# A change to a kernel

A Trainium2 kernel in raw Bass. Each change is traced through the code before it is run; then its result is given, and at the end why.

## The inputs

From the reference program:

~~~python
D_MODEL = 1024
BATCH = 1
SEQ = 1024
DEPTH = 2
DEC_BATCH = 8
DEC_SEQ = 8
PAST_LEN = 8192
PAGE_SIZE = 128
EPS = 1e-6
A_HEADS = 4
A_DK = 128
A_DV = 128
A_CONV = 4
A_CHUNK = 64
B_HEADS = 8
B_N = 64
B_LORA_W = 64
B_LORA_A = 64
B_GN_EPS = 64e-5
B_DECAY_SCALE = math.exp(-0.5)
C_HEADS = 8
C_DQK = 64
C_DV = 128
C_CHUNK = 64
C_GATE_CAP = 15.0
A_KEY = A_HEADS * A_DK
A_VAL = A_HEADS * A_DV
A_QKV = 2 * A_KEY + A_VAL
B_W = B_HEADS * B_N
C_QK = C_HEADS * C_DQK
C_V = C_HEADS * C_DV
A_COLS = A_QKV + A_VAL + 2 * A_HEADS
B_COLS = 4 * B_W + B_LORA_W + B_LORA_A
P0 = A_COLS + B_COLS
MIX0 = A_VAL + B_W
P1 = 2 * C_QK + 3 * C_V + 2 * C_HEADS
MIX1 = C_V
kernel_name = 'hybrid_gdn_rwkv7_mlstm_decode_step'
_drawn_inputs = setup_inputs
def setup_inputs(seed: int = 0) -> dict:
    key = jax.random.key(seed)
    ks = jax.random.split(key, 32)
    f32 = jnp.float32
    nrm = lambda i, shape, scale: scale * jax.random.normal(ks[i], shape, f32)
    dt = jnp.exp(jax.random.uniform(ks[14], (A_HEADS,), f32, math.log(1e-3), math.log(1e-1)))
    return {
        'x_prompt': nrm(0, (BATCH, SEQ, D_MODEL), 1.0),
        'x_sample': nrm(1, (DEC_BATCH, DEC_SEQ, D_MODEL), 1.0),
        'state_gdn_conv': nrm(2, (DEC_BATCH, A_CONV - 1, A_QKV), 1.0),
        'state_gdn': nrm(3, (DEC_BATCH, A_HEADS, A_DK, A_DV), 0.5),
        'state_rwkv_shift': nrm(4, (DEC_BATCH, D_MODEL), 1.0),
        'state_rwkv': nrm(5, (DEC_BATCH, B_HEADS, B_N, B_N), 0.3),
        'state_mlstm_c': nrm(6, (DEC_BATCH, C_HEADS, C_DQK, C_DV), 0.3),
        'state_mlstm_n': nrm(7, (DEC_BATCH, C_HEADS, C_DQK), 0.3),
        'state_mlstm_m': nrm(8, (DEC_BATCH, C_HEADS), 0.5),
        'norm0_w': 1.0 + nrm(9, (D_MODEL,), 0.02),
        'w_in0': nrm(10, (D_MODEL, P0), D_MODEL ** -0.5),
        'w_out0': nrm(11, (MIX0, D_MODEL), MIX0 ** -0.5),
        'gdn_conv_w': nrm(12, (A_CONV, A_QKV), A_CONV ** -0.5),
        'gdn_a_log': jnp.log(jax.random.uniform(ks[13], (A_HEADS,), f32, 1.0, 16.0)),
        'gdn_dt_bias': dt + jnp.log(-jnp.expm1(-dt)),
        'gdn_norm_w': 1.0 + nrm(15, (A_DV,), 0.02),
        'rwkv_mu': jax.random.uniform(ks[16], (B_COLS,), f32, 0.0, 1.0),
        'rwkv_w0': nrm(17, (B_W,), 0.5),
        'rwkv_w2': nrm(18, (B_LORA_W, B_W), 0.5 * B_LORA_W ** -0.5),
        'rwkv_a0': nrm(19, (B_W,), 0.1),
        'rwkv_a2': nrm(20, (B_LORA_A, B_W), 0.5 * B_LORA_A ** -0.5),
        'rwkv_k_k': 0.85 + nrm(21, (B_W,), 0.05),
        'rwkv_k_a': 1.0 + nrm(22, (B_W,), 0.05),
        'rwkv_r_k': nrm(23, (B_HEADS, B_N), 0.1),
        'rwkv_ln_w': 1.0 + nrm(24, (B_W,), 0.02),
        'rwkv_ln_b': nrm(25, (B_W,), 0.01),
        'norm1_w': 1.0 + nrm(26, (D_MODEL,), 0.02),
        'w_in1': nrm(27, (D_MODEL, P1), D_MODEL ** -0.5),
        'w_out1': nrm(28, (MIX1, D_MODEL), MIX1 ** -0.5),
        'mlstm_b_i': nrm(29, (C_HEADS,), 0.1),
        'mlstm_b_f': jnp.linspace(3.0, 6.0, C_HEADS, dtype=f32) + nrm(30, (C_HEADS,), 0.1),
        'norm_f_w': 1.0 + nrm(31, (D_MODEL,), 0.02),
    }
def setup_inputs(seed=0):
    import zlib
    import numpy as np
    out = dict(_drawn_inputs(seed))
    spreads = {}
    factors = {}
    for name, (base, spread) in spreads.items():
        noise = np.random.default_rng([zlib.crc32(name.encode()), seed]).standard_normal(out[name].shape)
        drawn = base * np.exp(spread * noise) if base else spread * noise
        out[name] = __import__('jax').numpy.asarray(drawn.astype(out[name].dtype))
    for name, factor in factors.items():
        out[name] = (out[name] * factor).astype(out[name].dtype)
    return out
~~~

## The kernel

This version passes the check below. Parts that the changes do not touch are left out, as marked.

~~~python
import math
from contextlib import ExitStack
import concourse.bass as bass
from concourse import mybir
F32 = mybir.dt.float32
F32R = mybir.dt.float32r
ALU = mybir.AluOpType
ACT = mybir.ActivationFunctionType
AX_X = mybir.AxisListType.X
P = 128
D = 1024
KT = D // P
SEQ = 1024
TILES = SEQ // P
DB, DS = 8, 8
SR = DB * DS
TOK = SEQ + SR
XC = TOK + DB
XW = (TILES + 1) * P
# ... lines 20 to 28 left out
CH, CQK, CV = 8, 64, 128
CAP = 15.0
# ... lines 31 to 33 left out
THIRDS = ((0, 364), (364, 364), (728, TOK - 728))
# ... lines 35 to 58 left out
def products(pe, out, w, x, first, last):
    pe.matmul(out, w[0], x[0], start=first, stop=False)
    pe.matmul(out, w[0], x[1], start=False, stop=False)
    return pe.matmul(out, w[1], x[0], start=False, stop=last)
# ... lines 63 to 65 left out
def phase_norm(nc, K, x_prompt, x_sample, shift, norm_w, p_shift, s_shift, w_in0, conv_w, conv_state, a_log, dt_bias):
    with ExitStack() as ctx:
        sb = lambda n, s: ctx.enter_context(nc.sbuf_tensor(n, s, F32))
        ev = Events(nc, ctx, "n_")
# ... lines 70 to 75 left out
        w_in, ssq, mean, rstd, norm, turned, high, low, shifts, consts, tmp, prev_rows, next_in = [ev(n) for n in (
# ... lines 77 to 79 left out
        with nc.Block() as block:
            @block.sync
            def _(sp):
# ... lines 83 to 103 left out
            def _(pool):
# ... lines 105 to 154 left out
            def _(act):
# ... lines 156 to 174 left out
            def _(dve):
# ... lines 176 to 208 left out
            def _(pe):
# ... lines 210 to 227 left out
def w_block(w, col, n):
    return w.rearrange("(kt p) c -> p kt c", p=P)[:, :, bass.ds(col, n)]
# ... lines 230 to 234 left out
def phase_gdn_in(nc, K, w_in, S, p_conv, s_conv, lora):
    with ExitStack() as ctx:
        sb = lambda n, s: ctx.enter_context(nc.sbuf_tensor("a_" + n, s, F32))
        sem = Events(nc, ctx, "a_")
        W, WP, wg, gp, rows = K.W, K.WP, K.wg, K.gp, K.rows
        parts = lambda n, s: [ctx.enter_context(nc.sbuf_tensor(f"a_{n}{h}", s, F32R)) for h in "hl"]
        wgp = ctx.enter_context(nc.sbuf_tensor("a_wgp", [P, KT, 4 * AH], F32R))
        gT = sb("gt", [4 * AH, XW])
        both = sb("both", [4 * AH, 2 * AH])
# ... lines 244 to 259 left out
        bank = K.bank
        w_ld = [sem(f"w_ld{m}") for m in range(4)]
        proj = [sem(f"proj{m}") for m in range(4)]
        evac = [sem(f"evac{m}") for m in range(3)]
# ... lines 264 to 272 left out
        high = [sem(f"high{m}") for m in range(4)]
        low = [sem(f"low{m}") for m in range(4)]
        z_t, z_kept, z_last = sem("z_t"), sem("z_kept"), sem("z_last")
        g_high, g_low, g_rows = sem("g_high"), sem("g_low"), sem("g_rows")
        next_p = sem("next_p")
        halo, tailed, tails_t, tails_kept, tails_out, par, pre_t, pre_k, gates, gate_a, gate_v, padded, dseq, pseq = [sem(n) for n in (
# ... lines 279 to 284 left out
        with nc.Block() as block:
            @block.sync
            def _(sp):
# ... lines 288 to 293 left out
                def load(m, j):
                    sp.wait_ge(low[m], j + 1)
                    alone(sp, K)
                    last = isinstance(j, int) and j == AH - 1
                    at = ACOLS + (4 if m == 0 else m) * BW if last else m * AKEY + (j + 1) * P
                    sp.dma_start(W[m][:, :, :], w_block(w_in, at, P)).then_inc(w_ld[m], 16)
# ... lines 300 to 331 left out
            def _(pool):
# ... lines 333 to 373 left out
            def _(act):
# ... lines 375 to 430 left out
                def body(j, more):
# ... lines 432 to 456 left out
                    for m in range(2):
                        act.wait_ge(logn[m], 3 * (j + 1))
                        act.activation(T[m][:, :], T[m][:, :], ACT.Exp, scale=-0.5,
                                       bias=-0.5 * math.log(P) if m == 0 else 0.0).then_inc(rs[m], 1)
# ... lines 461 to 469 left out
            def _(dve):
# ... lines 471 to 535 left out
            def _(pe):
# ... lines 537 to 642 left out
def phase_rwkv_in(nc, K, w_in, w2, a2, S):
    with ExitStack() as ctx:
        sb = lambda n, s: ctx.enter_context(nc.sbuf_tensor("b_" + n, s, F32))
        sem = Events(nc, ctx, "b_")
        W, WP, lora, par_rows, mu_rows = K.W, K.WP, K.lora, K.par_rows[64:84, :], K.par_rows[96:113, :]
        U = [sb(f"u{m}", [P, 1 + SEQ]) for m in range(4)]
        US = [sb(f"us{m}", [P, DB, 1 + DS]) for m in range(4)]
        X = [sb(f"x{m}", [P, TOK]) for m in range(4)]
# ... lines 651 to 655 left out
        bank = K.bank
        w_ld = [sem(f"w_ld{m}") for m in range(4)]
        proj = [sem(f"proj{m}") for m in range(4)]
        evac = [sem(f"evac{m}") for m in range(4)]
# ... lines 660 to 662 left out
        high = [sem(f"high{m}") for m in range(4)]
# ... lines 664 to 675 left out
        with nc.Block() as block:
            @block.sync
            def _(sp):
# ... lines 679 to 701 left out
            def _(pool):
# ... lines 703 to 720 left out
            def _(act):
# ... lines 722 to 745 left out
                def body(j, more):
# ... lines 747 to 770 left out
                    for g, (c, n) in enumerate(GROUPS):
                        src = bank[6 + g][:, 0:n] if g < 2 else bank[2][:, SUM:SUM + n]
                        act.activation(E3[:, c:c + n], src, ACT.Ln, bias=EPS).then_inc(ssq_free, 1)
                    act.wait_ge(ssq_free, 3 * (j + 1))
                    act.activation(E3[:, :], E3[:, :], ACT.Exp, scale=-0.5).then_inc(rs, 1)
                    act.wait_ge(gc, j + 1)
                    act.activation(E1[:, :], G[:, :], ACT.Exp).then_inc(expo, 1)
                    act.wait_ge(gsub, j + 1)
                    act.wait_ge(stored[1], 16 * j)
                    act.activation(E2[:, :], lw[:, :], ACT.Exp).then_inc(expo, 1)
                    act.wait_ge(kk_ready, j + 1)
                    act.activation(E3[:, :], G[:, :], ACT.Exp, scale=-1.0).then_inc(expo, 1)
                    act.activation(K.rw_in[:, bass.ds(j, 1), :], K.rw_mid[:, bass.ds(j, 1), :], ACT.Exp).then_inc(ends, 1)
                    act.activation(K.rw_out[:, bass.ds(j, 1), 0:TILES], G[:, P - 1:SEQ:P], ACT.Exp).then_inc(ends, 1)
                    act.activation(K.rw_out[:, bass.ds(j, 1), TILES:TILES + DB], G[:, SEQ + DS - 1:TOK:DS], ACT.Exp).then_inc(ends, 1)
# ... lines 786 to 789 left out
                act.activation(E1[:, :], X[3][:, :], ACT.Tanh, scale=0.5).then_inc(gt, 1)
            @block.vector
            def _(dve):
# ... lines 793 to 804 left out
                def blend(m, dst, col, n):
                    dve.wait_ge(evac[m], n)
# ... lines 807 to 820 left out
                def body(j, more):
# ... lines 822 to 834 left out
                    dve.tensor_tensor(lw[:, :], G[:, :], lw[:, :], ALU.subtract).then_inc(gsub, 1)
# ... lines 836 to 858 left out
                    dve.tensor_tensor(X[0][:, :], X[0][:, :], E1[:, :], ALU.mult).then_inc(outs[0], 1)
# ... lines 860 to 867 left out
                    dve.tensor_tensor(X[1][:, :], X[1][:, :], E3[:, :], ALU.mult).then_inc(outs[3], 1)
# ... lines 869 to 879 left out
            def _(pe):
                pe.transpose(bank[7][:, 0:17], mu_rows, K.ident[96:113, 96:113]).then_inc(turned, 1)
                pe.transpose(bank[6][:, 32:52], par_rows, K.ident[64:84, 64:84]).then_inc(turned, 1)
                def project(m, k, before_last, before_second=None):
                    b0 = 3 * (m % 2)
                    if not isinstance(k, int) or k > 0:
                        pe.wait_ge(high[m], k)
                        pe.wait_ge(low[m], k)
                    for g, (c, n) in enumerate(THIRDS):
                        if isinstance(k, int) and k == 1 and m == 0:
                            pe.wait_ge(evac[0], g + 1)
# ... lines 891 to 900 left out
                def gate(half, j):
# ... lines 902 to 905 left out
                    mm.then_inc(gate_mm, 1)
# ... lines 907 to 912 left out
                def squares(i):
                    pe.wait_ge(sq, i + 1)
                    pe.wait_ge(gate_t, 6 * i + 6)
                    pe.wait_ge(evac[2], 3 * i + 3)
# ... lines 917 to 922 left out
                def body(j, more):
# ... lines 924 to 931 left out
                    pe.wait_ge(evac[2], 3 * j)
                    project(0, j + 1, read_squares, (lambda: squares(j - 1)) if later else None)
                    pe.wait_ge(ssq_free, 3 * j)
                    if later:
                        pe.wait_ge(evac[1], 3 * j)
                        pe.wait_ge(lora_in, 32 * j)
                    else:
                        pe.wait_ge(lo_a, 1)
                        pe.wait_ge(par_kept, 2)
                        pe.wait_ge(evac[1], 3)
# ... lines 942 to 944 left out
                    pe.wait_ge(evac[0], 3 * j + 6)
# ... lines 946 to 949 left out
                    pe.wait_ge(evac[1], 3 * j + 3)
# ... lines 951 to 957 left out
                pe.wait_ge(evac[1], 3 * NP)
                project(3, 0, read_a, lambda: squares(NP - 1))
                pe.wait_ge(evac[2], 3 * NP)
# ... lines 961 to 966 stand in the diff
INV_OPS = 17
def phase_mix0(nc, K, rows, w_out, norm_w, gdn_norm, ln_w, ln_b, x_prompt, x_sample, gdn0, rwkv0, S,
               p_gdn, p_rwkv, s_gdn, s_rwkv):
    with ExitStack() as ctx:
        sb = lambda n, s: ctx.enter_context(nc.sbuf_tensor("c_" + n, s, F32))
        ev = Events(nc, ctx, "c_")
        bank = K.bank
# ... lines 974 to 983 left out
        SCs = [sb(f"sc{b}", [P, UNITS, 4, P]) for b in range(2)]
# ... lines 985 to 1025 left out
        def sync_program(sp, part):
# ... lines 1027 to 1050 left out
            def load_x(c, T):
                x = x_prompt[0, c:c + T, :] if T == P else x_sample.rearrange("b t d -> (b t) d")
                sp.dma_start(XR[0:T, :], x).then_inc(ev("ld_x"), 16)
            def gather(i, quads):
                n = i + 1
                sp.wait_ge(ev("nt"), n)
                sp.wait_ge(ev("sc"), 8 * n)
# ... lines 1058 to 1093 left out
            sp.wait_ge(ev("g_st"), 48)
            load_gates(0, P)
            for t, v in ((nw, norm_w), (gnw, gdn_norm), (lnw, ln_w), (lnb, ln_b)):
# ... lines 1097 to 1103 stand in the diff
                sp.wait_ge(ev("z5"), n)
                load_qk(t * P, size(t))
# ... lines 1106 to 1111 stand in the diff
                    sp.wait_ge(ev("stored"), 16 * (i - 1))
                    load_x((i - 1) * P, P)
                    keep_xn(i - 2, P)
# ... lines 1115 to 1243 left out
        def act_program(act, part):
# ... lines 1245 to 1259 left out
            def gates(t, T):
                n = t + 1
                act.wait_ge(ev("gcol_mm"), n)
                act.activation(g[0:T, :], bank[at(1, t)][0:T, 0:AH], ACT.Copy).then_inc(ev("g"), 1)
                act.wait_ge(ev("wr"), t)
                act.activation(eg[0:T, :], bank[at(1, t)][0:T, 0:AH], ACT.Exp).then_inc(ev("eg"), 1)
                act.wait_ge(ev("dm"), n)
                act.activation(dec[0:T, :, 0:T], dec[0:T, :, 0:T], ACT.Exp).then_inc(ev("dec"), 1)
                act.wait_ge(ev("qg"), t)
                act.activation(eGB[:, :, 0:T], v4(at(0, t), P, T), ACT.Exp).then_inc(ev("egb"), 1)
                act.wait_ge(ev("state_a"), max(t - 1, 0))
                act.activation(ege[t % 2][:, :], v4(at(0, t), P, T)[:, :, T - 1], ACT.Exp).then_inc(ev("ege"), 1)
# ... lines 1272 to 1277 left out
            def values(t, T):
# ... lines 1279 to 1281 left out
                act.activation(Br[0:T, :], bank[4][0:T, :], ACT.Copy, scale=-1.0).then_inc(ev("br"), 1)
# ... lines 1283 to 1290 left out
                act.activation(Gr[0:T, :], bank[7][0:T, :], ACT.Copy, scale=0.5).then_inc(ev("gr"), 1)
# ... lines 1292 to 1317 left out
            def column(q):
                n, b, c, w = third(q)
                x, u, col = GX[n % 2], GU[n % 2], slice(13 + n, 14 + n)
                act.wait_ge(ev("g_mm"), q)
                if n == 2:
                    act.wait_ge(ev("g_st"), 16)
                w = min(w, SEQ - c)
                act.activation(x[:, c:c + w], bank[b][:, 0:w], ACT.Copy, scale=K.omus[:, col])
                ins = act.activation(u[:, 1 + c:1 + c + w], bank[b][:, 0:w], ACT.Copy, scale=K.mus[:, col])
                if q % 3 == 2:
                    new = bank[b][:, w:w + SR].rearrange("p (b t) -> p b t", b=DB)
                    act.activation(sample(x), new, ACT.Copy, scale=K.omus[:, col])
                    act.wait_ge(ev("g_col"), q)
                    act.activation(sample(u, 1)[:, :, 1:DS], new[:, :, 0:DS - 1], ACT.Copy, scale=K.mus[:, col])
                    ins = act.activation(sample(u, 1)[:, :, 0], bank[b][:, w + SR:w + SR + DB], ACT.Copy, scale=K.mus[:, col])
                ins.then_inc(ev("g_col"), 1)
# ... lines 1334 to 1424 left out
        def dve_program(dve, part):
# ... lines 1426 to 1624 left out
            def gate_mix(n):
                dve.wait_ge(ev("g_col"), 3 * n + 3)
# ... lines 1627 to 1774 left out
            dve.tensor_tensor(OR[0:SR, AKEY:D], OR[0:SR, AKEY:D], gw[0:SR, :], ALU.mult).then_inc(ev("ob2"), 1)
# ... lines 1776 to 1795 left out
        def pe_program(pe, part):
            def end_rows(f, T, banks):
                pe.wait_ge(ev("oa"), f + 1)
                pe.wait_ge(ev("ob"), f + 1)
                for c in range(KT):
                    mm = pe.transpose(v4(banks[c // 4], P, T)[:, c % 4, :], OR[0:T, c * P:(c + 1) * P], K.ident[0:T, 0:T])
                mm.then_inc(ev("ot_mm"), 1)
# ... lines 1803 to 1809 stand in the diff
                                   start=(kt == 0), stop=(kt == KT - 1))
                if kts[-1] == KT - 1:
                    mm.then_inc(ev("prj"), 1)
            def end_norm(f, T):
                pe.wait_ge(ev("xn1"), f + 1)
                for c in range(KT):
                    mm = pe.transpose(v4(c // 4, P, T)[:, c % 4, :], xn[0:T, c * P:(c + 1) * P], K.ident[0:T, 0:T])
                mm.then_inc(ev("nt_mm"), 1)
            def gates(t, T):
                caus = K.causal if T == P else K.causal_s
                pe.wait_ge(ev("xk"), max(t - 2, 0))
                if t == 1:
                    pe.wait_ge(ev("gr"), 1)
                for h in range(AH):
                    mm = pe.matmul(v4(at(0, t), P, T)[:, h, :], K.logd[0:T, t, h:h + 1].broadcast_to([T, P]), caus[0:T, 0:T], start=True, stop=True)
                mm.then_inc(ev("gB"), 1)
                pe.matmul(bank[at(1, t)][0:T, 0:AH], caus[0:T, 0:T], K.logd[0:T, t, :], start=True, stop=True).then_inc(ev("gcol_mm"), 1)
# ... lines 1827 to 1834 left out
            def score(t, T, h):
# ... lines 1836 to 1840 left out
                if h in (2, 3) or t == 0 and h > 3:
                    pe.wait_ge(ev("sc"), 8 * t + h - 1)
# ... lines 1843 to 1859 left out
            def rows_a(t, T):
                pe.wait_ge(ev("ld_v"), 16 * (t + 1))
                pe.wait_ge(ev("sc"), 8 * t + 8)
# ... lines 1863 to 1866 left out
            def rows_b(t, T):
                pe.wait_ge(ev("state_a"), t)
                pe.wait_ge(ev("tt1"), t)
                for j in range(NP):
                    pe.transpose(v4(4, T)[:, j, :], RB[:, 0, j, 0:T], K.ident[:, :])
                    mm = pe.transpose(v4(5, T)[:, j, :], RB[:, 1, j, 0:T], K.ident[:, :])
                mm.then_inc(ev("rows_b"), 1)
            def rows_vg(t, T):
# ... lines 1875 to 1881 left out
                for j in range(NP):
                    mm = pe.transpose(v4(6, T)[:, j, :], VG[:, 0, j, 0:T], K.ident[:, :])
                    if t:
                        mm = pe.transpose(v4(7, T)[:, j, :], VG[:, 1, j, 0:T], K.ident[:, :])
                mm.then_inc(ev("rows_vg"), 1)
            def rows_g():
                pe.wait_ge(ev("ld_gg"), 16)
# ... lines 1889 to 1902 stand in the diff
                pe.wait_ge(ev("ld_x5"), 16 * n)
                pe.wait_ge(ev("vr_b"), n)
# ... lines 1905 to 1992 left out
            def out_rest(i):
                sc = SCs[i % 2]
# ... lines 1995 to 1997 left out
                for h in range(BH):
                    c = slice(64 * h, 64 * h + 64)
                    pe.matmul(bank[7][:, c], sc[:, AH + h, 2, :], Vr[:, c], start=False, stop=False, skip_group_check=True)
                    mm = pe.matmul(bank[7][:, c], sc[:, AH + h, 0, :], SA[:, c], start=False, stop=(h == BH - 1), skip_group_check=True)
                mm.then_inc(ev("out_b"), 1)
            def update(i):
# ... lines 2004 to 2006 left out
                pe.wait_ge(ev("sc"), 8 * (n + 1) - 4)
# ... lines 2008 to 2010 left out
                for j in range(NP):
                    c = slice(j * P, (j + 1) * P)
# ... lines 2013 to 2016 left out
            if part == 0:
                pe.wait_ge(ev("init"), 4)
                pe.sem_inc(ev("g_mm"), 2)
                gate_column(3)
# ... lines 2021 to 2035 stand in the diff
                join4_y(i)
                ks(i)
# ... lines 2038 to 2052 left out
                gates(t, T)
# ... lines 2054 to 2060 left out
                if i >= 1:
                    pe.wait_ge(ev("sc"), 8 * t + 6)
                    end_rows(i - 1, P, (0, 1))
                rows_a(t, T)
# ... lines 2065 to 2071 stand in the diff
            pe.wait_ge(ev("krr"), TILES + 1)
            for j in range(NP):
                mm = pe.transpose(v4(4)[:, j, :], Tt[:, j, :], K.ident[:, :])
# ... lines 2075 to 2081 left out
            def over_pairs(k, banks, last):
                j = k % 4
                c = slice(64 * j, 64 * j + 64)
                pe.wait_ge(ev("q1"), k + 1)
                for b in range(DB):
                    for e, r in enumerate((lo, hi)):
# ... lines 2088 to 2116 left out
            def update_b(p):
# ... lines 2118 to 2120 left out
                _, sa, v = PICK[p % 2]
# ... lines 2122 to 2128 left out
            sc = SCs[TILES % 2]
# ... lines 2130 to 2186 left out
        with nc.Block() as block:
            @block.sync
            def _(sp):
                sync_program(sp, 0)
            @block.gpsimd
            def _(pool):
                pool_program(pool, 0)
            @block.scalar
            def _(act):
                act_program(act, 0)
            @block.vector
            def _(dve):
                dve_program(dve, 0)
            @block.tensor
            def _(pe):
# ... lines 2202 to 2206 left out
        wo = sb("wo", [P, KT, D])
# ... lines 2208 to 2243 left out
        PICK = [(Wr, RH, sqb),
                (XF[:, 0:4, :], *(XF[:, u:u + 4, :].rearrange("p h c -> p (h c)") for u in (4, 8)))]
        with nc.Block() as block:
            @block.sync
            def _(sp):
                sync_program(sp, 1)
            @block.gpsimd
            def _(pool):
                pool_program(pool, 1)
            @block.scalar
            def _(act):
                act_program(act, 1)
            @block.vector
            def _(dve):
                dve_program(dve, 1)
            @block.tensor
            def _(pe):
# ... lines 2261 to 2264 left out
BLK = 256
GF = 32
# ... lines 2267 to 2274 left out
def phase_mlstm_in(nc, K, first, w_in, b_i, b_f, m0, S, p_m, s_m):
    with ExitStack() as ctx:
        sb = lambda n, s: ctx.enter_context(nc.sbuf_tensor("e_" + n, s, F32))
        parts = lambda n, s: [ctx.enter_context(nc.sbuf_tensor(f"e_{n}{h}", s, F32R)) for h in "hl"]
        ev = Events(nc, ctx, "e_")
        X = parts("x", [P, KT, XW])
        xs = sb("xs", [P, 2, TOK])
        W = [K.front[:, b * KT * BLK:(b + 1) * KT * BLK].rearrange("p (k c) -> p k c", k=KT) for b in range(2)]
        WP = [parts(f"wp{b}", [P, KT, BLK]) for b in range(2)]
        Dm, PM, QL, qe, KW, VA = mixer_views(K)
        wg = sb("wg", [P, KT, GF + CH])
        wgp = parts("wgp", [P, KT, GF + CH])
        QB = [sb(f"qb{t}", [P, TOK]) for t in range(2)]
        VB, GO = [t.rearrange("p (n c) -> p n c", c=BLK) for t in (K.vb, K.go)]
        XS = [xs[:, 0, :], xs[:, 1, :], *(t[:, n * TOK:(n + 1) * TOK] for t in (K.vb, K.go) for n in range(2)), QB[0], QB[1]]
        T2 = sb("t2", [P, 2, 2, BLK])
        bias = sb("bias", [CH, 2])
        li, lf, bc_, m = [sb(n, [CH, TOK]) for n in ("li", "lf", "b", "m")]
        pad = sb("pad", [CH, 2, DB, DS + 1])
# ... lines 2294 to 2296 left out
        bank = [ctx.enter_context(nc.psum_tensor(f"e_bank{i}", [P, 512], F32)) for i in range(8)]
# ... lines 2298 to 2300 left out
        QK_BLOCKS, ROUNDS = 4, CH * CV // BLK // 2
# ... lines 2302 to 2305 left out
        def two(b, c):
            return bank[b][0:c[2], 0:c[1] * BLK].rearrange("p (n c) -> p n c", c=BLK)
        def column(k):
            if k < QK_BLOCKS:
                return k * BLK
            k -= QK_BLOCKS
            return 2 * QKC + (k % 3) * VC + (k // 3) * BLK
        BLOCKS = QK_BLOCKS + 6 * ROUNDS
        def done_at(k, i):
            return 6 * k + i + 1 if k < QK_BLOCKS else 6 * QK_BLOCKS + 5 * (k - QK_BLOCKS) + i + 1
        def last_of(k):
# ... lines 2317 to 2323 stand in the diff
        def read(eng, k, i):
            b, n = free_at(k, i)
            eng.wait_ge(ev(f"free{b}"), n)
        LAST = BLOCKS - 1
        def v4(b):
            return bank[b][:, :].rearrange("p (h c) -> p h c", h=4)
        with nc.Block() as block:
            @block.sync
            def _(sp):
                def load(k):
                    sp.wait_ge(ev(f"low{k % 2}"), k // 2)
# ... lines 2335 to 2348 stand in the diff
                load(1)
                for k in range(QK_BLOCKS):
                    load(k + 2)
                    for t in range(2):
                        read(sp, k, 3 * t + 2)
                        r = (k % 2) * BLK + t * P
# ... lines 2355 to 2358 left out
                def store(c, dram, t, done):
                    sp.dma_start(dram[0:SEQ, c * BLK:c * BLK + BLK].rearrange("(n p) c -> p n c", p=P), t[:, 0:TILES, :]).then_inc(done, 16)
                    sp.dma_start(dram[SEQ:TOK, c * BLK:c * BLK + BLK], t[0:SR, TILES, :]).then_inc(done, 16)
                for c in range(2 * ROUNDS):
                    for q in range(3):
                        k = QK_BLOCKS + 3 * c + q + 2
                        if k < BLOCKS:
                            load(k)
                        if q == 0:
                            read(sp, QK_BLOCKS + 3 * c, 4)
                            store(c, S.v, VB, ev("out_v"))
                    if c == 2 * ROUNDS - 1:
                        for n, k in (("out_q0", QK_BLOCKS), ("out_q1", QK_BLOCKS), ("out_v", 4 * ROUNDS), ("out_m", 2)):
                            sp.wait_ge(ev(n), 16 * k)
                        sp.dma_start(VA[:, :, 0:CV], S.v[0:P, :].rearrange("t (h v) -> t h v", h=CH)).then_inc(first("ld_v"), 16)
                        sp.wait_ge(ev("low1"), BLOCKS // 2)
                        for m_ in range(2):
                            sp.dma_start(QL[:, m_, :, :], S.ql[m_].rearrange("(j p) t -> p j t", p=P)[:, :, 0:P]).then_inc(first("ld_q"), 16)
                        sp.wait_ge(ev("out_g"), 32 * c)
                    sp.wait_ge(ev("gated"), 5 * (c + 1))
                    store(c, S.g, GO, ev("out_g") if c < 2 * ROUNDS - 1 else first("g_out"))
# ... lines 2380 to 2385 stand in the diff
                done.start(0)
                done(pool.memset(K.sel[:, :, :], 1.0))
                done(pool.affine_select(out=K.sel[:, :, :], in_=K.sel[:, :, :], compare_op=ALU.is_equal, fill=0.0, base=0,
                                        pattern=[[-1, CH], [0, P]], channel_multiplier=1))
                done(pool.memset(K.sel2[:, :, :], 1.0))
                done(pool.affine_select(out=K.sel2[:, :, :].rearrange("g j (u c) -> g (j u) c", u=2),
                                        in_=K.sel2[:, :, :].rearrange("g j (u c) -> g (j u) c", u=2),
# ... lines 2393 to 2401 stand in the diff
                                       ).then_inc(ev(f"low{b}"), 1)
                pool.wait_ge(ev("out_v"), 64 * ROUNDS)
                pool.memset(VA[:, :, CV:VA1], 1.0).then_inc(first("va1"), 1)
            @block.scalar
            def _(act):
                def high(k):
                    if k < BLOCKS:
                        b = k % 2
                        act.wait_ge(ev(f"ld_w{b}"), 16 * (k // 2 + 1))
                        act.wait_ge(ev(f"low{b}"), k // 2)
# ... lines 2412 to 2434 stand in the diff
                        act.wait_ge(ev(f"out_q{t}"), 16 * k)
                        for g, (c, n) in enumerate(THIRDS):
                            i = 3 * t + g
# ... lines 2438 to 2444 stand in the diff
                for r, n in ((P, slice(0, TILES)), (SR, slice(TILES, NB))):
                    ins = act.activation(K.em[0:r, n, :], cols(6, r, n), ACT.Exp, scale=-1.0)
                ins.then_inc(ev("free6"), 1)
                for c in range(2 * ROUNDS):
                    for q in range(3):
                        k = QK_BLOCKS + 3 * c + q
                        high(k + 1)
                        for i, at in enumerate(PAIRS):
                            b = PLACES[k % 2][i]
                            r, n = at[2], slice(at[0], at[0] + at[1])
                            act.wait_ge(ev("bank_full"), done_at(k, i))
                            if q == 0:
                                if i == 0:
                                    act.wait_ge(ev("out_v"), 32 * c)
                                act.activation(VB[0:r, n, :], two(b, at), ACT.Copy).then_inc(ev(f"free{b}"), 1)
                            elif q == 1:
                                if i == 0:
                                    act.wait_ge(ev("out_g"), 32 * c)
                                act.activation(GO[0:r, n, :], two(b, at), ACT.Tanh, scale=0.5).then_inc(ev(f"free{b}"), 1)
                            else:
# ... lines 2465 to 2467 left out
                                act.activation(T2[0:r, z % 2, 0:at[1], :], two(b, at), ACT.Tanh, scale=0.5).then_inc(ev("tz"), 1)
                                if k == LAST and i == 1:
                                    act.wait_ge(first("dmin"), 1)
                                    act.activation(Dm[:, :, :], Dm[:, :, :], ACT.Exp).then_inc(first("dexp"), 1)
            @block.vector
            def _(dve):
                for kt in range(KT):
                    dve.wait_ge(ev("x_high"), kt + 1)
                    dve.tensor_tensor(X[1][:, kt, 0:TOK], XS[kt][:, :], X[0][:, kt, 0:TOK].bitcast(F32), ALU.subtract).then_inc(ev("x_low"), 1)
                dve.wait_ge(ev("ld_b"), 48)
                dve.tensor_scalar(bias[:, :], bias[:, :], 1.0 / CAP, None, ALU.mult).then_inc(ev("bias"), 1)
                done = Seq(ev("dseq"), dve, 14)
                done.start(0)
                dve.wait_ge(ev("gate_e"), 2)
# ... lines 2482 to 2507 left out
                def first_decays():
                    dve.wait_ge(first("ub"), 1)
                    dve.wait_ge(ev("free7"), 1)
                    dve.wait_ge(ev("low0"), BLOCKS // 2)
# ... lines 2512 to 2515 left out
                def first_rest():
# ... lines 2517 to 2521 left out
                    dve.wait_ge(ev("low1"), BLOCKS // 2)
# ... lines 2523 to 2529 left out
                for c in range(2 * ROUNDS):
                    k = QK_BLOCKS + 3 * c + 2
                    for i, at in enumerate(PAIRS):
# ... lines 2533 to 2537 left out
                        r, n = at[2], slice(at[0], at[0] + at[1])
                        t2 = T2[0:r, z % 2, 0:at[1], :]
                        dve.wait_ge(ev("tz"), z + 1)
                        dve.scalar_tensor_tensor(out=t2, in0=t2, scalar=1.0, in1=two(b, at), op0=ALU.add, op1=ALU.mult).then_inc(ev(f"free{b}"), 1)
                        read(dve, k, i)
                        read(dve, k - 1, i)
                        dve.scalar_tensor_tensor(out=GO[0:r, n, :], in0=GO[0:r, n, :], scalar=1.0, in1=t2,
# ... lines 2545 to 2561 stand in the diff
                    for t in range(2):
                        for g, (c, n) in enumerate(THIRDS):
                            i = 3 * t + g
                            pe.wait_ge(ev(f"free{i}"), k + (1 if i < 3 else 0))
                            for kt in range(KT):
# ... lines 2567 to 2572 stand in the diff
                        r = P if n < TILES else SR
                        mm = pe.transpose(bank[b][0:r, 8 * n:8 * n + 8], src[:, n * P:n * P + r], K.ident[0:CH, 0:CH])
                    mm.then_inc(ev("turned"), 1)
                def first_steps(i):
# ... lines 2577 to 2582 left out
                    if i == 2:
# ... lines 2584 to 2586 left out
                        for h in range(CH):
                            r = slice(64 * (h % 2), 64 * (h % 2) + 64)
# ... lines 2589 to 2600 left out
                def round_of(g, closing):
                    for p in range(6):
                        b = p % 2
                        n = QK_BLOCKS // 2 + p // 2 + 1
                        pe.wait_ge(ev(f"high{b}"), 3 * g + n)
                        pe.wait_ge(ev(f"low{b}"), 3 * g + n)
                        for i, at in enumerate(PAIRS):
# ... lines 2608 to 2611 left out
                            pe.wait_ge(ev(f"free{o}"), PER[o] * g + BEFORE[o] + used)
# ... lines 2613 to 2617 left out
                            mm.then_inc(ev("bank_full"), 1)
# ... lines 2619 to 2621 left out
def phase_mix1(nc, K, first, w_out, norm_w, c0, n0, S, y_p, y_s, p_c, p_n, s_c, s_n):
    with ExitStack() as ctx:
        sb = lambda n, s: ctx.enter_context(nc.sbuf_tensor("f_" + n, s, F32))
        ev = first
# ... lines 2626 to 2629 left out
        parts = lambda n, s: [ctx.enter_context(nc.sbuf_tensor(f"f_{n}{h}", s, F32R)) for h in "hl"]
        wo = parts("wo", [P, KT, D])
# ... lines 2632 to 2645 left out
        bank = [ctx.enter_context(nc.psum_tensor(f"f_bank{i}", [P, 512], F32)) for i in range(8)]
# ... lines 2647 to 2661 left out
        with nc.Block() as block:
            @block.sync
            def _(sp):
# ... lines 2665 to 2673 left out
                def load_x(t):
                    sp.dma_start(XR[t % 2][0:size(t), :], S.x1[t * P:t * P + size(t), :]).then_inc(ev(f"ld_x{t % 2}"), 16)
                def load_wo(kts):
                    for kt in kts:
                        sp.dma_start(ws[:, kt, :], w_out[kt * P:(kt + 1) * P, :]).then_inc(ev(f"ld_wo{kt}"), 16)
# ... lines 2679 to 2727 left out
            def _(pool):
                pool.memset(C[:, :, :], 0.0).then_inc(ev("init"), 1)
                for kt in range(KT):
                    pool.wait_ge(ev("wo_high"), kt + 1)
                    pool.tensor_tensor(wo[1][:, kt, :], ws[:, kt, :], wo[0][:, kt, :].bitcast(F32), ALU.subtract).then_inc(ev("wo_low"), 1)
# ... lines 2733 to 2738 left out
            def _(act):
                def decays(t, T):
                    act.wait_ge(ev("dmin"), t + 1)
                    act.activation(Dm[0:T, :, 0:T], Dm[0:T, :, 0:T], ACT.Exp).then_inc(ev("dexp"), 1)
                def sums(i, T):
                    act.wait_ge(ev("num"), i + 1)
                    act.wait_ge(ev("rden"), i)
                    for b in (6, 7, 3, 4):
                        hs, _, dn = split(b, T)
# ... lines 2748 to 2791 left out
            def _(dve):
# ... lines 2793 to 2860 left out
                def divide(i, T):
# ... lines 2862 to 2871 left out
                    for b in (6, 7, 3, 4):
                        hs, nm, _ = split(b, T)
# ... lines 2874 to 2937 left out
            def _(pe):
# ... lines 2939 to 2988 left out
                def numerators(i, T):
# ... lines 2990 to 2995 left out
                    half = [slice(0, 64), slice(64, P)]
# ... lines 2997 to 3073 left out
    K, S = Scope(), Scope()
    dram = lambda name, shape: nc.dram_tensor("scratch_" + name, shape, F32, kind="Internal").ap()
    S.qkv, S.z, S.rw = dram("qkv", [3, AKEY, TOK]), dram("z", [TOK, AKEY]), dram("rw", [6, BW, TOK])
    S.x1, S.xnT = dram("x1", [TOK, D]), dram("xnT", [P, KT, TOK])
    S.nd, S.xd = dram("nd", [UNITS * 4 * 1056]), dram("xd", [UNITS * P * 32])
    S.ql, S.v, S.g = dram("ql", [2, CH * CQK, TOK]), dram("v", [TOK, D]), dram("g", [TOK, D])
# ... lines 3080 to 3084 left out
        K.idle = {n: kept.enter_context(nc.semaphore("idle_" + n)) for n in ("SP", "Pool", "PE", "DVE", "Activation")}
# ... lines 3086 to 3133 left out
~~~

## The check

Each version is built for the chip and then run in the instruction-level simulator with its race detector on. The run must end, and the outputs must be finite and agree with the reference within bounds. A version can fail by a data race, a semaphore race, a deadlock, NaN or inf, wrong values, a read of memory that it has not written, or a refusal by the build. The simulator fills memory that was never written with NaN and refuses most reads of bytes that still belong to an earlier tile.

## Change 1, to the kernel above

~~~diff
--- before.py
+++ after.py
@@ -961,6 +961,9 @@
                 pe.wait_ge(ssq_free, 3 * NP)
                 bonus(NP - 1)
                 project(0, NP + 1, read_last)
+                pe.wait_ge(evac[3], 3)
+                for _ in range(9):
+                    pe.matmul(bank[3][:, 0:P], K.ident[:, :], K.causal[:, :], start=True, stop=True)
 UNITS = AH + BH
 SUB = 16
 LANES = UNITS * P // SUB
@@ -1097,7 +1100,10 @@
                 sp.dma_start(t[:, :], as_row(v)).then_inc(ev("ld_par"), 16)
             load_z(0, P)
             load_x(0, P)
-            sp.dma_start(wo[:, :, :], w_block(w_out, 0, D)).then_inc(ev("ld_wo"), 16)
+            def load_wo(half):
+                k = slice(4 * half, 4 * half + 4)
+                sp.dma_start(wo[:, k, :], w_block(w_out, 0, D)[:, k, :]).then_inc(ev("ld_wo"), 16)
+            load_wo(0)
             for i in range(TILES):
                 n, t = i + 1, i + 1
                 sp.wait_ge(ev("rhs_a"), n)
@@ -1106,6 +1112,7 @@
                 if i == 0:
                     sp.wait_ge(ev("rows_g"), 1)
                     load_gates(P, P)
+                    load_wo(1)
                 if i >= 2:
                     keep_x1(i - 2, P)
                     sp.wait_ge(ev("xn1"), i - 1)
@@ -1803,7 +1810,7 @@
             def end_project(f, T, c, kts=range(KT)):
                 if c == 0 and kts[0] == 0:
                     if f == 0:
-                        pe.wait_ge(ev("ld_wo"), 16)
+                        pe.wait_ge(ev("ld_wo"), 32)
                     pe.wait_ge(ev("ot"), f + 1)
                 for kt in kts:
                     mm = pe.matmul(bank[c][0:T, :], OT[:, kt, 0:T], wo[:, kt, 512 * c:512 * c + 512],
@@ -1889,14 +1896,18 @@
                 for j in range(NP):
                     mm = pe.transpose(v4(0)[:, j, :], VG[:, 1, j, :], K.ident[:, :])
                 mm.then_inc(ev("rows_g"), 1)
-            def gate_column(q):
+            def warm(b, n):
+                for _ in range(n):
+                    pe.matmul(bank[b][:, 0:P], K.ident[:, :], K.causal[:, :], start=True, stop=True)
+            def gate_column(q, kts=range(KT)):
                 n, b, c, w = third(q)
-                if q >= 4:
+                if q >= 4 and kts[0] == 0:
                     pe.wait_ge(ev("g_col"), q - 3)
-                for kt in range(KT):
+                for kt in kts:
                     x = K.xh[:, kt, c:c + w], K.xl[:, kt, c:c + w]
                     mm = products(pe, bank[b][:, 0:w], [p[:, kt, :] for p in K.WP[n]], x, kt == 0, kt == KT - 1)
-                mm.then_inc(ev("g_mm"), 1)
+                if kts[-1] == KT - 1:
+                    mm.then_inc(ev("g_mm"), 1)
             N = lambda i, u: SCs[i % 2][:, u, 1, :]
             def join4_y(i):
                 n = i + 1
@@ -2021,15 +2032,21 @@
                 gates(0, P)
                 keys_keys(0, P)
                 gate_column(4)
+                pe.wait_ge(ev("g_col"), 2)
+                warm(1, 8)
                 for h in range(BH):
                     score(0, P, h)
-                for q in range(5, 8):
+                    gate_column(5, (h,))
+                for q in range(6, 8):
                     gate_column(q)
                 rows_a(0, P)
                 gate_column(8)
                 rows_b(0, P)
                 rows_vg(0, P)
+                pe.wait_ge(ev("g_col"), 6)
+                warm(1, 16)
                 return
+            warm(1, 6)
             for i in range(TILES):
                 t = i + 1
                 T = size(t)
@@ -2065,7 +2082,12 @@
                 if i >= 1:
                     end_project(i - 1, P, 0)
                 rows_b(t, T)
+                if i == 0:
+                    pe.wait_ge(ev("sc"), 8 * t + 6)
+                    warm(0, 18)
                 rows_vg(t, T)
+                if i == 0:
+                    warm(1, 8)
                 if i >= 1:
                     end_project(i - 1, P, 1)
             pe.wait_ge(ev("state_b"), TILES)
@@ -2317,7 +2339,7 @@
             return done_at(k, 5 if k < QK_BLOCKS else 4)
         def free_at(k, i):
             if k < QK_BLOCKS:
-                return i, k + 1 + (1 if i < 3 else 0)
+                return i, k + 1 + (1 if i < 3 and k else 0)
             g, p = divmod(k - QK_BLOCKS, 6)
             b = PLACES[k % 2][i]
             return b, BEFORE[b] + PER[b] * g + (p if b in (2, 3) else p // 2) + 1
@@ -2335,14 +2357,18 @@
                     sp.dma_start(W[k % 2][:, :, :], w_block(w_in, column(k), BLK)).then_inc(ev(f"ld_w{k % 2}"), 16)
                 def load_x(kt):
                     sp.dma_start(XS[kt][:, :], S.xnT[:, kt, :]).then_inc(ev(f"ld_x{kt}"), 16)
+                def load_first(half, done):
+                    sp.dma_start(W[0][:, 4 * half:4 * half + 4, :], w_block(w_in, column(0), BLK)[:, 4 * half:4 * half + 4, :]).then_inc(done, 16)
                 load_x(0)
+                load_first(0, ev("ld_first"))
+                load_x(1)
+                load_x(2)
+                load_first(1, ev("ld_w0"))
+                for kt in range(3, KT):
+                    load_x(kt)
                 sp.wait_ge(ev("pad"), 1)
                 sp.dma_start(wg[:, :, 0:CH], w_block(w_in, IG, CH)).then_inc(ev("ld_g"), 16)
                 sp.dma_start(wg[:, :, GF:GF + CH], w_block(w_in, IG + CH, CH)).then_inc(ev("ld_g"), 16)
-                for kt in range(1, KT):
-                    load_x(kt)
-                    if kt == 3:
-                        load(0)
                 sp.dma_start(bias[:, 0:1], b_i.rearrange("(h a) -> h a", a=1)).then_inc(ev("ld_b"), 16)
                 sp.dma_start(bias[:, 1:2], b_f.rearrange("(h a) -> h a", a=1)).then_inc(ev("ld_b"), 16)
                 sp.dma_start(m0t[:, :], m0.rearrange("b h -> h b"), allow_slow_non_contiguous=True).then_inc(ev("ld_b"), 16)
@@ -2380,6 +2406,13 @@
             @block.gpsimd
             def _(pool):
                 pool.memset(wg[:, :, :], 0.0).then_inc(ev("pad"), 1)
+                for q in range(4):
+                    kts = slice(2 * q, 2 * q + 2)
+                    pool.wait_ge(ev("first_high") if q < 3 else ev("high0"), q + 1 if q < 3 else 1)
+                    pool.tensor_tensor(WP[0][1][:, kts, :], W[0][:, kts, :], WP[0][0][:, kts, :].bitcast(F32), ALU.subtract
+                                       ).then_inc(ev("first_low") if q < 3 else ev("low0"), 1)
+                pool.wait_ge(ev("g_high"), 1)
+                pool.tensor_tensor(wgp[1][:, :, :], wg[:, :, :], wgp[0][:, :, :].bitcast(F32), ALU.subtract).then_inc(ev("g_low"), 1)
                 for x in X:
                     pool.memset(x[:, :, TOK:XW].bitcast(F32), 0.0).then_inc(ev("pad"), 1)
                 done = Seq(ev("pseq"), pool, 4)
@@ -2393,9 +2426,7 @@
                                         compare_op=ALU.is_equal, fill=0.0, base=0,
                                         pattern=[[-1, CH], [0, 64]], channel_multiplier=1))
                 done.end()
-                pool.wait_ge(ev("g_high"), 1)
-                pool.tensor_tensor(wgp[1][:, :, :], wg[:, :, :], wgp[0][:, :, :].bitcast(F32), ALU.subtract).then_inc(ev("g_low"), 1)
-                for k in range(BLOCKS):
+                for k in range(1, BLOCKS):
                     b = k % 2
                     pool.wait_ge(ev(f"high{b}"), k // 2 + 1)
                     pool.tensor_tensor(WP[b][1][:, :, :], W[b][:, :, :], WP[b][0][:, :, :].bitcast(F32), ALU.subtract
@@ -2412,23 +2443,29 @@
                         if k >= 2:
                             act.wait_ge(ev("bank_full"), last_of(k - 2))
                         act.activation(WP[b][0][:, :, :], W[b][:, :, :], ACT.Copy).then_inc(ev(f"high{b}"), 1)
+                for kt in range(KT):
+                    if kt % 2 == 0:
+                        if kt == 0:
+                            act.wait_ge(ev("ld_first"), 16)
+                        if kt == 4:
+                            act.wait_ge(ev("ld_w0"), 16)
+                        act.activation(WP[0][0][:, kt:kt + 2, :], W[0][:, kt:kt + 2, :], ACT.Copy
+                                       ).then_inc(ev("first_high") if kt < 6 else ev("high0"), 1)
+                    act.wait_ge(ev(f"ld_x{kt}"), 16)
+                    act.activation(X[0][:, kt, 0:TOK], XS[kt][:, :], ACT.Copy).then_inc(ev("x_high"), 1)
                 act.wait_ge(ev("ld_g"), 32)
                 act.activation(wgp[0][:, :, :], wg[:, :, :], ACT.Copy).then_inc(ev("g_high"), 1)
-                for kt in range(KT):
-                    act.wait_ge(ev(f"ld_x{kt}"), 16)
-                    act.activation(X[0][:, kt, 0:TOK], XS[kt][:, :], ACT.Copy).then_inc(ev("x_high"), 1)
-                    if kt == 3:
-                        high(0)
-                act.wait_ge(ev("bias"), 1)
-                for g, (c, n) in enumerate(THIRDS):
-                    act.wait_ge(ev("gate_mm"), g + 1)
-                    act.activation(li[:, c:c + n], bank[g][0:CH, 0:n], ACT.Tanh, scale=1.0 / CAP, bias=bias[:, 0:1])
-                    act.activation(lf[:, c:c + n], bank[g][GF:GF + CH, 0:n], ACT.Tanh, scale=1.0 / CAP,
-                                   bias=bias[:, 1:2]).then_inc(ev(f"free{g}"), 1)
-                act.wait_ge(ev("free2"), 1)
-                act.activation(lf[:, :], lf[:, :], ACT.Exp, scale=-CAP).then_inc(ev("gate_e"), 1)
-                act.wait_ge(ev("gate_e"), 1)
-                act.activation(lf[:, :], lf[:, :], ACT.Ln, bias=1.0).then_inc(ev("gate_e"), 1)
+                def gates():
+                    act.wait_ge(ev("bias"), 1)
+                    for g, (c, n) in enumerate(THIRDS):
+                        act.wait_ge(ev("gate_mm"), g + 1)
+                        act.activation(li[:, c:c + n], bank[g][0:CH, 0:n], ACT.Tanh, scale=1.0 / CAP, bias=bias[:, 0:1])
+                        act.activation(lf[:, c:c + n], bank[g][GF:GF + CH, 0:n], ACT.Tanh, scale=1.0 / CAP,
+                                       bias=bias[:, 1:2]).then_inc(ev(f"free{g}"), 1)
+                    act.wait_ge(ev("free2"), 2)
+                    act.activation(lf[:, :], lf[:, :], ACT.Exp, scale=-CAP).then_inc(ev("gate_e"), 1)
+                    act.wait_ge(ev("gate_e"), 1)
+                    act.activation(lf[:, :], lf[:, :], ACT.Ln, bias=1.0).then_inc(ev("gate_e"), 1)
                 for k in range(QK_BLOCKS):
                     high(k + 1)
                     for t in range(2):
@@ -2438,7 +2475,9 @@
                             act.wait_ge(ev("bank_full"), done_at(k, i))
                             act.activation(QB[t][:, c:c + n], bank[i][:, 0:n], ACT.Copy,
                                            scale=CQK ** -0.5 if k < 2 else 1.0).then_inc(ev(f"free{i}"), 1)
-                    if k == 1:
+                    if k == 0:
+                        gates()
+                    if k == 2:
                         act.wait_ge(ev("e_log"), 2)
                         act.activation(K.e[:, :], K.e[:, :], ACT.Exp).then_inc(ev("e_kept"), 1)
                 act.wait_ge(ev("turned"), 1)
@@ -2545,17 +2584,25 @@
                                                  op0=ALU.add, op1=ALU.mult).then_inc(ev("gated"), 1)
             @block.tensor
             def _(pe):
+                for kt in range(KT):
+                    if kt % 2 == 0:
+                        pe.wait_ge(ev("first_low") if kt < 6 else ev("low0"), kt // 2 + 1 if kt < 6 else 1)
+                    pe.wait_ge(ev("x_low"), kt + 1)
+                    for t in range(2):
+                        for g, (c, n) in enumerate(THIRDS):
+                            mm = products(pe, bank[3 * t + g][:, 0:n], [x[:, kt, t * P:(t + 1) * P] for x in WP[0]],
+                                          [x[:, kt, c:c + n] for x in X], kt == 0, kt == KT - 1)
+                            if kt == KT - 1:
+                                mm.then_inc(ev("bank_full"), 1)
                 pe.wait_ge(ev("g_high"), 1)
                 pe.wait_ge(ev("g_low"), 1)
-                for kt in range(KT):
-                    pe.wait_ge(ev("x_low"), kt + 1)
-                    for g, (c, n) in enumerate(THIRDS):
+                for g, (c, n) in enumerate(THIRDS):
+                    pe.wait_ge(ev(f"free{g}"), 1)
+                    for kt in range(KT):
                         mm = products(pe, bank[g][0:GF + CH, 0:n], (wgp[0][:, kt, :], wgp[1][:, kt, :]),
                                       (X[0][:, kt, c:c + n], X[1][:, kt, c:c + n]), kt == 0, kt == KT - 1)
-                        if kt == KT - 1:
-                            mm.then_inc(ev("gate_mm"), 1)
-                pe.wait_ge(ev("pad"), 3)
-                for k in range(QK_BLOCKS):
+                    mm.then_inc(ev("gate_mm"), 1)
+                for k in range(1, QK_BLOCKS):
                     b = k % 2
                     pe.wait_ge(ev(f"high{b}"), k // 2 + 1)
                     pe.wait_ge(ev(f"low{b}"), k // 2 + 1)
@@ -2567,6 +2614,7 @@
                                 w = [x[:, kt, t * P:(t + 1) * P] for x in WP[b]]
                                 mm = products(pe, bank[i][:, 0:n], w, [x[:, kt, c:c + n] for x in X], kt == 0, kt == KT - 1)
                             mm.then_inc(ev("bank_full"), 1)
+                pe.wait_ge(ev("pad"), 3)
                 pe.wait_ge(ev("w"), 1)
                 for src, b in ((m, 6), (li, 7)):
                     for n in range(NB):
~~~

### Trace

1. Hunks, in order.
 - `phase_rwkv_in` PE tail: `evac[3]` wait, then 9 fp32 matmuls into `bank[3][:, 0:P]`.
 - mix0 SP: the `wo` load is split into two DMAs on `ld_wo`. The second is issued at `i == 0`, and `end_project` waits for 32.
 - mix0 PE: `warm(b, n)` is added and `gate_column` takes `kts`. Column 5 is interleaved with the scores. Warm matmuls go to bank 1 (part 0 twice, part 1 start, `i == 0`) and bank 0 (`i == 0`).
 - mlstm: `free_at` changes for k = 0. W[0] arrives in halves (`ld_first`, `ld_w0`), and x tiles come earlier.
 - mlstm Pool and ACT: quarter splits with `first_high`/`first_low`. `g_low`, `pad` and `sel` move, and the gate activations move after block 0.
 - mlstm PE: block 0 runs kt-outer over six banks, then the gates, then k = 1..3. The `pad` wait moves after the QK blocks, and `e_log` moves to k == 2.

2. Warm in rwkv. `project(3, 0)` has `b0 = 3 * (3 % 2)` = 3, so it writes banks 3 to 5; its thirds are evacuated under `evac[3]`. `wait_ge(evac[3], 3)` asks for all three. `project(0, NP + 1)` uses banks 0 to 2. Could `bonus(NP - 1)` live in bank 3? The wait `ssq_free 3 * NP` stands in front of it, and the printed `ssq_free` readers use banks 6, 7 and part of 2, so bank 3 is unlikely. Its body is left out. The operands `K.ident` and `K.causal` are fp32 SBUF tiles. `K.ident` is used earlier in this phase; the writer of `K.causal` is left out. The K scope and the `consts` event of `phase_norm` suggest it is built early, but no printed line shows it.

3. `wo` halves. Slices 0:4 and 4:8 on dim 1 cover all kt. Each DMA adds 16, and `wait_ge(ev("ld_wo"), 32)` is only met when both are whole, so the shared semaphore is unambiguous. The first user is `end_project(0, P, 0)` at i = 1. SP issues the second half at i = 0, behind `rhs_a` 1, `z5` 1 and `rows_g` 1, all from work that does not need `wo`. No cycle.

4. `gate_column` with `kts=(h,)`. h = 0..7 covers KT = 8; `start` is set only at kt 0, `stop` at kt 7, and `g_mm` is raised only at h = 7. The g_mm count is 2 + (3..8 → six increments) = 8, as before. The wait value q - 3 with g_col = q + 1 after column(q) means that column q reuses the bank of q - 4. For q = 5 that is column(1), and `wait_ge(g_col, 2)` before `warm(1, 8)` says the same, so bank 1 is the bank of thirds 1 and 5. The last warm waits for g_col 6, i.e. column(5) read. Both values match the bank.

5. Does moving the g_col 2 wait ahead of the scores make a cycle? It needs ACT column(1), which needs g_mm 1, already given by `sem_inc(2)`. PE needed g_col 1 just before. Only an ACT order with column(1) after a score-dependent step would hang; that order is left out. g_mm 5 still comes after score 7, as earlier, so consumers of column 5 see no later producer. The g_col 6 wait at the end of part 0 needs column(5) in part 0. Gate stores must reach `g_st` 48 before `load_gates(0, P)`, which fits all the columns running early.

6. Interleaving score with an open group: `first_mm` clears bits by bank × quadrant, so it hurts only if score writes bank 1. The old code had no g_col 2 wait before the scores, but the banks that `score` writes are left out, so bank 1 is unlikely but not ruled out.

7. Part 1 warms. `warm(1, 6)` at the start: bank 1 was last written by warm, and column(5) is read. At i = 0, t = 1: `wait_ge(sc, 14)` then `warm(0, 18)`. `rows_a(1)` already waited for sc 16. At i ≥ 1 the same value 8t + 6 frees banks 0 and 1 for `end_rows(i - 1, P, (0, 1))`, and `end_project(.., 1)` writes bank 1 where `warm(1, 8)` stands. The Gr reader of `rows_g` in bank 0 is covered by `gr` 1 in `gates(1)`. The next writes to these banks come from PE, whose matmuls complete in program order.

8. mlstm free counts. Block 0 evacuation makes free0..5 = 1. Gates on PE wait `free{g}` 1, then ACT `gates()` makes free0..2 = 2. PE k = 1 waits k + 1 = 2 for i < 3 and 1 for the others. After k = 1 free0 = 3, and `free_at(1, 0)` = 3. For k = 0 it gives 1. After k = 3 free0 = 5, the same total as before, so `BEFORE` holds. The ACT wait `free2` 2 is the g = 2 increment just issued. bank_full runs 1..6 in order 3t + g at kt 7, matching `done_at(0, i)`.

9. W[0] chain. SP: x0, first half, x1, x2, second half. ACT: `ld_first` 16 → kt 0:2 (first_high 1), 2:4 (2); `ld_w0` 16 → 4:6 (3), 6:8 (high0 1). Pool follows 1, 2, 3, high0 1, giving first_low 1..3 and low0 1. PE waits 1, 2, 3, low0 1 at kt 0, 2, 4, 6. `load(2)` waits low0 1, so both readers are done. `high(2)` waits ld_w0 32, low0 1 and bank_full 6, covering PE's reads of WP[0]. low0 ends at 8 = BLOCKS // 2 with BLOCKS 16.

10. QB aliases: XS[6] and XS[7] are QB. ACT writes QB only after bank_full 1, which follows PE's x_low 8, so DVE has read both.

11. Waits that lost neighbours. `g_low` formerly came after `sel`, `sel2` and the X tails. Now sel is written before the k = 1 split, so low1 ≥ 1, awaited by PE at k = 1, covers it. X tails `TOK:XW` are read only by token-tiled stationary slices in `round_of`; QK thirds end at TOK. `pad` 3 stands before that. `wg`: the memset gives pad 1, SP loads, ld_g 32, ACT, g_high, Pool. Pool reaches g_high after its quarters, and ACT reaches ld_g after x; no cycle.

12. Gate progress: ACT `high(1)` needs `ld_w1`, which SP issues after the bias loads with low1 0. `bias` 1 comes from DVE after x_low 8 and ld_b 48. DVE waits gate_e 2 afterwards, and `e_log` is awaited later than before. PE needs nothing from that chain in QK. All close.

13. Weighing. No fault is found. The riskiest accesses are the warm writes to banks 1 and 0 in mix0, closed by `pe.wait_ge(ev("g_col"), 2)` / `6` and by sc 8t + 6, and the read of `K.causal` in rwkv, whose writer is unseen. The forecast is a pass, with residual doubt on unseen ACT order.

Verdict before the run: it passes the check (chance of passing: 80 in 100).

### Result

The version passed the check. It also gave the right result on a Trainium2 chip.

## Why change 1 passed

A near version failed with a data race:

~~~text
PsumBankConflict: PSUM bank conflict (core 0): PE WRITE(k_bank3) and the earlier Activation READ(k_bank3) both use PSUM bank 3, partitions 0-31, and nothing orders them: the earlier instruction is Activation instruction #326 and engine PE is only synchronized with Activation instructions through #322.
Prior Instruction I-3288 : ACT Activation wait:S[b_proj3]>=1 out=[dt.float32@b_u3_set+1:[[1025, 128], [1, 364]]] in=[dt.float32@k_bank3_set:[[512, 128], [1, 364]], 0, 1, 0] func=ActivationFunctionType.Copy  update:S[b_evac3]++1
[cut]
~~~

From that version to this one:

~~~diff
--- before.py
+++ after.py
@@ -962,4 +962,5 @@
                 bonus(NP - 1)
                 project(0, NP + 1, read_last)
+                pe.wait_ge(evac[3], 3)
                 for _ in range(9):
                     pe.matmul(bank[3][:, 0:P], K.ident[:, :], K.causal[:, :], start=True, stop=True)
~~~

The easiest place to break is the tail of `phase_rwkv_in`. `project(3, 0, ...)` takes `b0 = 3 * (m % 2)` = 3, so its three thirds lie in banks 3 to 5. Activation copies them out and raises `evac[3]` once per third. The added loop then writes `bank[3][:, 0:P]` nine times. The call just before it, `project(0, NP + 1, read_last)`, uses banks 0 to 2, and its waits give no order against the bank 3 read.

`pe.wait_ge(evac[3], 3)` gives that order: all three copies are complete before the first added matmul. The near version differs only by lacking this line. Its message names PE WRITE(k_bank3) and the Activation READ(k_bank3). The read waits for `b_proj3`>=1, writes `b_u3` columns 1 to 364 and updates `b_evac3`, so it is the copy of the first third. It is instruction #326, while PE is synchronized only through #322. The PE instruction's id is not shown; it is likely the first of the nine.

The rule is in the message and in the Trainium skill's PSUM page: two engines on one bank and 32-partition quadrant need an order. That page says an overlap on the chip raises `PSUM_COLLISION`; the near version on a chip is not run.

The trace in hindsight. The forecast was right. Step 2 decided it: banks 3 to 5, and `evac[3]` at 3 for all three thirds. Step 12 is false in "PE needs nothing from that chain in QK": at k = 1 PE waits for `free0` to `free2` at 2, and the second increment comes from `gates()`, which first waits for `bias` 1 and `gate_mm`. There is still no cycle, since `bias` needs only `x_low` 8 and `ld_b` 48, and PE issues the `gate_mm` matmuls before its k = 1 waits. Steps 2 (`bonus`, the writer of `K.causal`), 5 (ACT order), 6 (banks of `score`) and 7 (the Gr reader of bank 0) rested on left-out lines. The pass settles these doubts for the simulator, and the chip run gave the right result.

To carry over. When filler matmuls are added on PE, find which engine last reads the bank they write, and check that something PE has waited for proves that read complete (here the reader's own counter, `evac[3]`); waits that the reader's earlier instructions already satisfy do not cover it.
